# A change to a kernel

A Trainium2 kernel in Tile for eight cores. Each change is traced through the code before it is run; then its result is given, and at the end why.

## The reference

~~~python
import math
import jax, jax.numpy as jnp
from jax import lax
import numpy as np
D_MODEL = 1024
BATCH = 1
SEQ = 1024
DEPTH = 2
HEAD_DIM = 64
D_ATTN = D_MODEL // 2
ATTN_HEADS = D_ATTN // HEAD_DIM
Q_BLOCK = 128
D_CONV = D_MODEL // 4
CONV_K = 3
D_POOL = D_MODEL // 4
POOL_WINDOWS = (2, 4, 8, 16)
POOL_GROUPS = len(POOL_WINDOWS)
POOL_GROUP_DIM = D_POOL // POOL_GROUPS
POOL_OUT_DIM = D_MODEL // POOL_GROUPS
N_BRANCHES = 3
D_FF = -(-8 * D_MODEL // (3 * 256)) * 256
EPS = 1e-6
IN_SIZES = (D_ATTN, D_ATTN, D_ATTN, ATTN_HEADS, D_CONV, D_CONV, D_CONV, D_POOL, N_BRANCHES * D_MODEL)
D_IN = sum(IN_SIZES)
IN_SPLITS = tuple(int(v) for v in np.cumsum(IN_SIZES)[:-1])
kernel_name = "fox_conv_pool_gated_hybrid"
def rmsnorm(x, g):
    xf = x.astype(jnp.float32)
    y = xf * lax.rsqrt(jnp.mean(xf * xf, axis=-1, keepdims=True) + EPS)
    return (y * g.astype(jnp.float32)).astype(x.dtype)
def forgetting_attention(q, k, v, logf):
    S = q.shape[2]
    c = jnp.cumsum(logf, axis=-1)
    scale = HEAD_DIM ** -0.5
    outs = []
    for i in range(S // Q_BLOCK):
        q0, q1 = i * Q_BLOCK, (i + 1) * Q_BLOCK
        qb = q[:, :, q0:q1]
        kb = k[:, :, :q1]
        vb = v[:, :, :q1]
        logits = jnp.einsum('bhqd,bhkd->bhqk', qb, kb, preferred_element_type=jnp.float32) * scale
        logits = logits + (c[:, :, q0:q1, None] - c[:, :, None, :q1])
        causal = (q0 + jnp.arange(Q_BLOCK))[:, None] >= jnp.arange(q1)[None, :]
        logits = jnp.where(causal, logits, -jnp.inf)
        p = jax.nn.softmax(logits, axis=-1)
        outs.append(jnp.einsum('bhqk,bhkd->bhqd', p.astype(vb.dtype), vb))
    return jnp.concatenate(outs, axis=2)
def short_conv_mixer(u, b_gate, c_gate, w):
    S = u.shape[1]
    z = c_gate * u
    zp = jnp.pad(z, ((0, 0), (CONV_K - 1, 0), (0, 0)))
    conv = w[0] * zp[:, 0:S]
    for j in range(1, CONV_K):
        conv = conv + w[j] * zp[:, j:j + S]
    return b_gate * conv
def pooling_mixer(u, w_grp, scale):
    Bsz, S, _ = u.shape
    uf = u.astype(jnp.float32)
    cs = jnp.cumsum(uf, axis=1)
    t = jnp.arange(S, dtype=jnp.float32)
    groups = []
    for g, w in enumerate(POOL_WINDOWS):
        sl = slice(g * POOL_GROUP_DIM, (g + 1) * POOL_GROUP_DIM)
        csg = cs[:, :, sl]
        lagged = jnp.pad(csg[:, :S - w], ((0, 0), (w, 0), (0, 0)))
        counts = jnp.minimum(t + 1.0, float(w))[None, :, None]
        groups.append((csg - lagged) / counts - uf[:, :, sl])
    d = jnp.stack(groups, axis=2).astype(u.dtype)
    out = jnp.einsum('bsgc,gcd->bsgd', d, w_grp).reshape(Bsz, S, D_MODEL)
    return out * scale
def setup_float32(seed: int = 0) -> dict:
    key = jax.random.key(0)
    ks = jax.random.split(key, 16)
    nrm = lambda k, shape, fan_in: jax.random.normal(k, shape, jnp.float32) * (fan_in ** -0.5)
    return {
        "x": jax.random.normal(ks[0], (BATCH, SEQ, D_MODEL), jnp.float32),
        "norm_mix_g": 1.0 + 0.02 * jax.random.normal(ks[1], (DEPTH, D_MODEL), jnp.float32),
        "w_in": nrm(ks[2], (DEPTH, D_MODEL, D_IN), D_MODEL),
        "forget_b": jax.random.uniform(ks[3], (DEPTH, ATTN_HEADS), jnp.float32, 2.0, 5.0),
        "q_norm_g": 1.0 + 0.02 * jax.random.normal(ks[4], (DEPTH, HEAD_DIM), jnp.float32),
        "k_norm_g": 1.0 + 0.02 * jax.random.normal(ks[5], (DEPTH, HEAD_DIM), jnp.float32),
        "w_attn_out": nrm(ks[6], (DEPTH, D_ATTN, D_MODEL), D_ATTN),
        "conv_w": nrm(ks[7], (DEPTH, CONV_K, D_CONV), CONV_K),
        "w_conv_out": nrm(ks[8], (DEPTH, D_CONV, D_MODEL), D_CONV),
        "pool_w": nrm(ks[9], (DEPTH, POOL_GROUPS, POOL_GROUP_DIM, POOL_OUT_DIM), POOL_GROUP_DIM),
        "pool_scale": 1.0 + 0.1 * jax.random.normal(ks[10], (DEPTH, D_MODEL), jnp.float32),
        "w_o": nrm(ks[11], (DEPTH, D_MODEL, D_MODEL), D_MODEL),
        "norm_ffn_g": 1.0 + 0.02 * jax.random.normal(ks[12], (DEPTH, D_MODEL), jnp.float32),
        "w_ffn_in": nrm(ks[13], (DEPTH, D_MODEL, 2 * D_FF), D_MODEL),
        "w_ffn_out": nrm(ks[14], (DEPTH, D_FF, D_MODEL), D_FF),
    }
def reference_float32(x, norm_mix_g, w_in, forget_b, q_norm_g, k_norm_g, w_attn_out, conv_w,
              w_conv_out, pool_w, pool_scale, w_o, norm_ffn_g, w_ffn_in, w_ffn_out):
    Bsz, S, _ = x.shape
    def heads(t):
        return t.reshape(Bsz, S, ATTN_HEADS, HEAD_DIM).transpose(0, 2, 1, 3)
    for l in range(DEPTH):
        h = rmsnorm(x, norm_mix_g[l])
        proj = h @ w_in[l]
        q, k, v, f_logit, cx, cb, cc, px, gate_logit = jnp.split(proj, IN_SPLITS, axis=-1)
        qh = rmsnorm(heads(q), q_norm_g[l])
        kh = rmsnorm(heads(k), k_norm_g[l])
        vh = heads(v)
        logf = jax.nn.log_sigmoid((f_logit + forget_b[l]).astype(jnp.float32)).transpose(0, 2, 1)
        a = forgetting_attention(qh, kh, vh, logf).transpose(0, 2, 1, 3).reshape(Bsz, S, D_ATTN)
        y_attn = a @ w_attn_out[l]
        y_conv = short_conv_mixer(cx, cb, cc, conv_w[l]) @ w_conv_out[l]
        y_pool = pooling_mixer(px, pool_w[l], pool_scale[l])
        g = jax.nn.sigmoid(gate_logit).reshape(Bsz, S, N_BRANCHES, D_MODEL)
        merged = g[:, :, 0] * y_attn + g[:, :, 1] * y_conv + g[:, :, 2] * y_pool
        x = x + merged @ w_o[l]
        h = rmsnorm(x, norm_ffn_g[l])
        gt, up = jnp.split(h @ w_ffn_in[l], 2, axis=-1)
        x = x + (jax.nn.silu(gt) * up) @ w_ffn_out[l]
    return x
_drawn_inputs = setup_float32
def setup_float32(seed=0):
    import zlib
    import numpy as np
    out = dict(_drawn_inputs(seed))
    spreads = {}
    factors = {'q_norm_g': 8.0, 'k_norm_g': 8.0, 'norm_ffn_g': 3.173}
    for name, (base, spread) in spreads.items():
        noise = np.random.default_rng([zlib.crc32(name.encode()), seed]).standard_normal(out[name].shape)
        drawn = base * np.exp(spread * noise) if base else spread * noise
        out[name] = __import__('jax').numpy.asarray(drawn.astype(out[name].dtype))
    for name, factor in factors.items():
        out[name] = (out[name] * factor).astype(out[name].dtype)
    return out
def setup_inputs():
    return {k: jnp.asarray(v).astype(jnp.bfloat16) for k, v in setup_float32(0).items()}
def reference(**inputs):
    out = reference_float32(**{k: v.astype(jnp.float32) for k, v in inputs.items()})
    return jax.tree.map(lambda v: v.astype(jnp.bfloat16), out)
~~~

## The kernel

This version passes the check below. Parts that the changes do not touch are left out, as marked.

~~~python
import numpy as np
import ml_dtypes
from concourse import mybir
import concourse.bass as bass
BF = mybir.dt.bfloat16
F32 = mybir.dt.float32
FH = mybir.dt.float16
I32 = mybir.dt.int32
AF = mybir.ActivationFunctionType
ALU = mybir.AluOpType
AX = mybir.AxisListType
EPS = 1e-6
GROUPS = [list(range(8))]
def input_shard_spec():
    ax = ("core_a", "core_b", "hbm")
    return {
        "forget_b": (None, ax),
        "conv_w": (None, None, ax),
    }
def _consts():
    i = np.arange(128)
    ident = np.eye(128)
    triu = (i[:, None] <= i[None, :]).astype(np.float64)
    sh1 = (i[None, :] == i[:, None] + 1).astype(np.float64)
    sh2 = (i[None, :] == i[:, None] + 2).astype(np.float64)
    co1 = (i[None, :] == i[:, None] + 1 - 128).astype(np.float64)
    co2 = (i[None, :] == i[:, None] + 2 - 128).astype(np.float64)
    mask = np.where(i[None, :] > i[:, None], -1e30, 0.0)
    ones = np.ones((128, 128))
    base = np.concatenate([ident, triu, sh1, sh2, co1, co2, mask, ones], axis=1)
    bands = np.zeros((8, 128, 384))
    for core in range(8):
        w = (2, 4, 8, 16)[core // 2]
        d = i[None, :] - i[:, None]
        cur = np.where((d >= 0) & (d < w), 1.0 / w, 0.0) - ident
        dp = i[None, :] + 128 - i[:, None]
        prev = np.where((dp >= 0) & (dp < w), 1.0 / w, 0.0)
        cnt = np.minimum(i + 1, w)[None, :]
        first = np.where((d >= 0) & (d < w), 1.0 / cnt, 0.0) - ident
        bands[core] = np.concatenate([cur, prev, first], axis=1)
    return base.astype(ml_dtypes.bfloat16), bands.astype(ml_dtypes.bfloat16)
def kernel(tc, ins, outs):
    nc = tc.nc
    out = outs[0]
    base_np, bands_np = _consts()
    base_d = nc.inline_tensor(base_np, name="cbase")
    bands_d = nc.inline_tensor(bands_np, name="cbands")
    from collections import deque
    from contextlib import ExitStack
    es = ExitStack()
    W = es.enter_context(tc.sbuf_pool(name="w", bufs=1))
    P = es.enter_context(tc.sbuf_pool(name="p", bufs=1))
    PS = es.enter_context(tc.psum_pool(name="ps", bufs=1))
    pid = nc.sync.partition_id()
    dma = nc.sync.dma_start
    last_pe = [None]
    def matmul(*a, **k):
        last_pe[0] = nc.tensor.matmul(*a, **k)
        return last_pe[0]
    def transpose(*a):
        last_pe[0] = nc.tensor.transpose(*a)
        return last_pe[0]
    def bank(name, dt=F32):
        return PS.tile([128, 512 if dt == F32 else 1024], dt, name=name, tag="b", bufs=8)
    pend = deque()
    def after(inst, on):
        tc.add_manual_dep(inst.ins, on.ins.name,
                          mybir.DependencyInfo(mybir.DependencyClass.Sync, mybir.DependencyReason.DATA), reason="pace")
    budget = [-2.0]
    hold = [False]
    flying = []
    share = [0.9]
    def pace(us):
        if not pend:
            budget[0] = min(budget[0], 0.0)
            return
        budget[0] = min(budget[0] + us * share[0], 2.5)
        while pend and budget[0] >= pend[0][0] and not hold[0]:
            cost, fn, _ = pend.popleft()
            budget[0] -= cost
            i = fn()
            if last_pe[0] is not None:
                after(i, last_pe[0])
            if cost > 0.6:
                if len(flying) >= 2:
                    after(i, flying[-2])
                flying.append(i)
    def quiet(on):
        hold[0] = on
    late = {}
    def need(*key):
        while any(p[2] == key for p in pend):
            i = pend.popleft()[1]()
            if last_pe[0] is not None:
                after(i, last_pe[0])
        for fn in late.pop(key, []):
            i = fn()
            if last_pe[0] is not None:
                after(i, last_pe[0])
    def flush():
        while pend:
            pend.popleft()[1]()
    SU = W.tile([128, 24, 1024], BF, name="SU", tag="wfo")
    for i in range(4):
        dma(out=SU[:, i, :], in_=ins["x"][0, i * 128:(i + 1) * 128, :])
    X0 = SU[:, 10, :]
    CB = W.tile([128, 8, 128], BF, name="CB")
    cbv = base_d[:, :].rearrange("p (a b) -> p a b", a=8)
    nc.scalar.dma_start(out=CB[:, 0, :], in_=cbv[:, 0, :])
    ident, triu, sh1, sh2, co1, co2, maskn, ones = [CB[:, i, :] for i in range(8)]
    gvec = W.tile([128, 4, 8], BF, name="gvec")
    gvf = W.tile([128, 4, 8], F32, name="gvf")
    def load_g(i):
        src = ins["norm_mix_g" if i < 2 else "norm_ffn_g"][i % 2].rearrange("(k p) -> p k", p=128)
        late["g", i] = [lambda: nc.vector.tensor_copy(gvf[:, i, :], gvec[:, i, :])]
        return dma(out=gvec[:, i, :], in_=src)
    dma(out=gvec[:, 0, :], in_=ins["norm_mix_g"][0].rearrange("(k p) -> p k", p=128))
    wt = {}
    bands = W.tile([128, 3, 128], BF, name="bands")
    def load_weights(l, which):
        wi = ins["w_in"]
        def cols(off, n):
            return wi[l, :, bass.ds(pid * n + off, n)].rearrange("(k p) f -> p k f", p=128)
        def q(us, **kw):
            pend.append((us, lambda: dma(**kw), (which, l)))
        if which == "tok":
            t = W.tile([128, 8, 321], BF, name=f"wtok{l}", tag="wtok")
            sm = W.tile([128, 4], BF, name=f"sm{l}", tag="sm")
            cw = W.tile([128, 3, 32], BF, name=f"cw{l}", tag="cw")
            smf = W.tile([128, 2], F32, name=f"smf{l}", tag="smf")
            for j in range(3):
# ... lines 132 to 136 left out
            q(0.05, out=sm[64:128, 1:2], in_=ins["k_norm_g"][l].rearrange("(p o) -> p o", o=1))
            q(0.05, out=sm[:, 2:3], in_=ins["forget_b"][l:l + 1, :].broadcast_to([128, 1]))
            q(0.2, out=cw[:], in_=ins["conv_w"][l:l + 1].broadcast_to([128, 3, 32]))
            late["tok", l] = [
                lambda: nc.vector.scalar_tensor_tensor(out=smf[64:128, 0:1], in0=sm[64:128, 0:1], scalar=0.125,
# ... lines 142 to 144 left out
        elif which == "gate":
            t = W.tile([128, 3, 8, 128], BF, name=f"wg{l}", tag="wg")
# ... lines 147 to 149 left out
        elif which == "mix":
            pw = pwt[0:64]
            sc = W.tile([64, 1024], BF, name=f"psc{l}", tag="psc")
            cv = W.tile([128, 2, 1024], BF, name=f"wc{l}", tag="wc")
            a = W.tile([128, 4, 1024], BF, name=f"wa{l}", tag="wa")
            o = W.tile([128, 8, 1024], BF, name=f"wo{l}", tag="wo")
            pend.append((0.4, lambda: dma(out=pw, in_=ins["pool_w"][l].rearrange("g p f -> p g f")), ("pool", l)))
            pend.append((0.2, lambda: dma(out=sc[:], in_=ins["pool_scale"][l:l + 1, :].broadcast_to([64, 1024])), ("pool", l)))
            late["pool", l] = [lambda: nc.vector.tensor_tensor(
                out=pw, in0=pw, in1=sc[:].rearrange("p (g f) -> p g f", g=4), op=ALU.mult)]
# ... lines 160 to 167 left out
        elif which == "fi":
            t = W.tile([128, 8, 704], BF, name=f"wfi{l}", tag="wfi")
            def fcols(off, n):
                return ins["w_ffn_in"][l, :, bass.ds(pid * 352 + off, n)].rearrange("(k p) f -> p k f", p=128)
# ... lines 172 to 177 left out
        elif which == "fo":
            t = W.tile([128, 8, 3, 1024], BF, name=f"wfo{l}", tag="wfo")
# ... lines 180 to 183 left out
            for r in (0, 4):
                pend.append((1.7, lambda r=r: dma(out=t[0:96, r:r + 3, 2, :],
                                                  in_=src[r:r + 3, 256:352, :].rearrange("r p d -> p r d")), ("fo2", l)))
                pend.append((0.6, lambda r=r: dma(out=t[96:128, r:r + 3, 2, :],
                                                  in_=src[r + 3, 256:352, :].rearrange("(b p) d -> p b d", b=3)), ("fo2", l)))
            wt["fo", l] = t
    xT = [W.tile([128, 8, 64], F32, name=f"xT{c}") for c in range(2)]
    kaug = W.tile([98, 1024], FH, name="kaug")
    qaug = W.tile([98, 1024], FH, name="qaug")
    Tt = [W.tile([128, 4, 194], BF, name=f"T{c}") for c in range(2)]
    nc.gpsimd.memset(qaug[64:96, :], 0.0)
    nc.gpsimd.memset(qaug[64:66, :], 32.0)
    nc.gpsimd.memset(kaug[64:96, :], 0.0)
    nc.gpsimd.memset(kaug[96:98, :], -32.0)
    for c in range(2):
        nc.gpsimd.memset(Tt[c][:, :, 0:2], 1.0)
    pwt = W.tile([128, 4, 256], BF, name="pw")
    Dt = [W.tile([128, 4, 64], BF, name=f"Dk{c}") for c in range(2)]
    ct = W.tile([128, 4, 98], FH, name="ct")
    att = W.tile([128, 4, 128], BF, name="att")
    nc.vector.memset(ct[:], 0.0)
    nc.vector.memset(pwt[64:128], 0.0)
    for c in range(2):
        nc.vector.memset(Dt[c][64:128], 0.0)
    nc.vector.memset(att[:, :, 0:64], 0.0)
    idh = W.tile([128, 128], FH, name="idh")
    nc.vector.tensor_copy(idh[:], ident)
    actp = [W.tile([128, 3, 8, 64], BF, name=f"actp{c}") for c in range(2)]
    Zt = [W.tile([128, 5, 32], BF, name=f"Z{c}") for c in range(2)]
    nc.gpsimd.memset(Zt[0][:, 0, :], 0.0)
    opened = []
    def exchange(dst, src, stream, **pat):
        want = 1 if opened else 24
        opened.append(stream)
        with tc.collective(replica_groups=GROUPS, shared_outs=[dst], sems=want, stream=stream) as cc:
            recv = cc.sems[0]
            inc = cc.remote_dma_broadcast_einops(dst, src, remote_sem=recv, **pat)
            cc.wait_inc(recv, inc, acquire=[dst])
            return cc.last_trigger
    def allgather(dst, src, stream):
        return exchange(dst, src, stream, repeat="R p f -> S p R f")
    def alltoall(dst, src, stream):
        return exchange(dst, src, stream, rearrange="R p S f -> S p R f")
    hello = P.tile([128, 8, 8], BF, name="hello")
    hello_r = P.tile([128, 8, 8], BF, name="hello_r")
    nc.vector.memset(hello[:], 0.0)
    alltoall(hello_r[:], hello[:], "hello")
    hT, NS = {}, {}
    MAGIC = float(0x5F3759DF - 0x40000000 - 0x400000)
    def rsqrt_23(w, y, t):
        V = nc.vector
        V.tensor_scalar(out=y.bitcast(I32), in0=w.bitcast(I32), scalar1=-0.5, scalar2=MAGIC, op0=ALU.mult, op1=ALU.add)
        V.tensor_tensor(out=t, in0=y, in1=y, op=ALU.mult)
        V.tensor_tensor(out=t, in0=t, in1=w, op=ALU.mult)
        V.scalar_tensor_tensor(out=t, in0=t, scalar=5.0 / 3, in1=t, op0=ALU.add, op1=ALU.mult)
        V.scalar_tensor_tensor(out=y, in0=t, scalar=1.25, in1=y, op0=ALU.add, op1=ALU.mult)
    def gather_h(c, h, q):
        H = P.tile([128, 8, 256], FH, name="H", tag=f"H{c}{q}")
        allgather(H[:], h[:, q].rearrange("p t k -> p (t k)"), f"h{c}{q}")
        hT[c, q] = H[:].rearrange("p r (t k) -> p r k t", k=4)
    def hk(c, k):
        return hT[c, k // 4][:, :, k % 4, :]
    def update_norm(c, gi, pos, scale):
        x = xT[c]
        sq = P.tile([128, 8, 64], BF, name="sq", tag=f"sq{c}")
        xg = P.tile([128, 8, 64], F32, name="xg", tag=f"xg{c}")
        for hf in range(2):
            hs = slice(4 * hf, 4 * hf + 4)
            i = nc.vector.scalar_tensor_tensor(out=x[:, hs], in0=pos[hf][:, 0:256].rearrange("p (m t) -> p m t", m=4),
                                           scalar=scale, in1=x[:, hs], op0=ALU.mult, op1=ALU.add)
            nc.scalar.activation(sq[:, hs], x[:, hs], AF.Square)
        need("g", gi)
        for hf in range(2):
            hs = slice(4 * hf, 4 * hf + 4)
            j = nc.vector.tensor_tensor(out=xg[:, hs], in0=x[:, hs], in1=gvf[:, gi, hs].unsqueeze(2).broadcast_to([128, 4, 64]),
                                        op=ALU.mult)
            after(j, i)
        NS[c] = (sq, xg)
    def norm_rest(c):
        sq, xg = NS[c]
        ps = bank("nps")
        for k in range(8):
            matmul(ps[:, 0:64], ones, sq[:, k, :], start=(k == 0), stop=(k == 7))
        w = P.tile([128, 64], F32, name="nv", tag=f"nv{c}")
        y = P.tile([128, 64], F32, name="ny", tag=f"ny{c}")
        t = P.tile([128, 64], F32, name="nt", tag=f"nt{c}")
        nc.vector.tensor_scalar(out=w[:], in0=ps[:, 0:64], scalar1=-0.5 / 1024, scalar2=-0.5 * EPS,
                                op0=ALU.mult, op1=ALU.add)
        rsqrt_23(w[:], y[:], t[:])
        h = P.tile([128, 2, 64, 4], FH, name="h", tag=f"h{c}")
        for q in range(2):
            qs = slice(4 * q, 4 * q + 4)
            HI[0] = nc.vector.scalar_tensor_tensor(out=h[:, q].rearrange("p t k -> p k t"), in0=xg[:, qs], scalar=1.5,
                                           in1=y[:].unsqueeze(1).broadcast_to([128, 4, 64]), op0=ALU.mult, op1=ALU.mult)
            gather_h(c, h, q)
    RXg, RXp, Ut, QN = {}, {}, {}, {}
    QKt = {}
    QNI = [None]
    PT = {}
    def P_tile(c, l, t, part=None):
        wtok, smf = wt["tok", l], wt["smf", l]
        if t == 0 and part != 1:
            QKt[c] = (P.tile([128, 4, 128], F32, name="QK", tag=f"QK{c}"), P.tile([128, 4], F32, name="zf", tag=f"zf{c}"),
                      P.tile([128, 8], F32, name="ssq", tag=f"ssq{c}"))
        T = Tt[c]
# ... lines 289 to 298 left out
        if part != 1:
            nc.vector.tensor_copy(QK[:, t, :], ps[:, 0:128])
            jk = P.tile([128, 64], BF, name="jk", tag="jk", bufs=2)
            for a in range(2):
                nc.scalar.activation(jk[:], QK[:, t, a * 64:a * 64 + 64], AF.Square, accum_out=ssq[:, 2 * t + a:2 * t + a + 1])
        if part != 0:
            nc.vector.tensor_scalar(out=zf[:, t:t + 1], in0=ps[:, 320:321], scalar1=smf[:, 1:2], scalar2=None, op0=ALU.add)
            nc.scalar.activation(T[:, t, 2:194], ps[:, 128:320], AF.Copy)
        pace(1.43)
    def P_post(c, l, early=(), split=False):
        QK, zf, ssq = QKt[c]
        qk = QK[:].rearrange("p t (a d) -> p t a d", a=2)
        V = nc.vector
        az = P.tile([128, 8, 4], F32, name="az", tag=f"az{c}")
        rq = P.tile([128, 3, 8], F32, name="rq", tag=f"rq{c}")
        hl = P.tile([128, 2, 4], BF, name="hl", tag=f"hl{c}")
        cc = ct[:, :, 64:66]
        Ut[c, "c"] = (hl, cc)
        y, t = rq[:, 1, :], rq[:, 2, :]
        i = V.scalar_tensor_tensor(out=az[:, 0, :], in0=zf[:], scalar=-1.0, in1=zf[:], op0=ALU.mult, op1=ALU.max)
        i2 = V.tensor_scalar(out=rq[:, 0, :], in0=ssq[:], scalar1=-0.5 / 64, scalar2=-0.5 * EPS, op0=ALU.mult, op1=ALU.add)
        for j in early:
# ... lines 321 to 325 left out
        def second(fence=None):
# ... lines 327 to 355 left out
            def third():
                V.tensor_copy(hl[:, 0, :], y0)
                qn = P.tile([128, 8, 64], FH, name="qn", tag=f"qn{c}")
                QNI[0] = V.tensor_tensor(out=qn[:].rearrange("p (t a) d -> p t a d", a=2), in0=qk,
                                         in1=y.rearrange("p (t a) -> p t a", a=2).unsqueeze(3).broadcast_to([128, 4, 2, 64]),
                                         op=ALU.mult)
                V.tensor_tensor(out=hl[:, 1, :], in0=y0, in1=hl[:, 0, :], op=ALU.subtract)
                QN[c] = qn
# ... lines 364 to 369 left out
    GP = {}
    def G_conv(c, l, early=()):
        T = Tt[c]
        cw = wt["cw", l]
        Z = Zt[c]
        ZJ = P.tile([128, 3, 5, 32], BF, name="ZJ", tag=f"ZJ{c}")
        Ut[c, "z"] = ZJ
        def first():
            if c == 1:
                nc.vector.tensor_copy(Z[:, 0, :], Zt[0][:, 4, :])
            i = nc.vector.tensor_tensor(out=Z[:, 1:5, :], in0=T[:, :, 66:98], in1=T[:, :, 130:162], op=ALU.mult)
            for j in early:
                after(i, j)
        def tap(j):
            nc.vector.tensor_tensor(out=ZJ[:, j], in0=Z[:], in1=cw[:, j, :].unsqueeze(1).broadcast_to([128, 5, 32]),
                                    op=ALU.mult)
        return [first] + [lambda j=j: tap(j) for j in range(3)]
    HI = [None]
    def run_mid(mid, k, at):
        if isinstance(mid, dict):
            if k in mid:
                mid[k]()
        elif k == at and mid is not None:
            mid()
    def gate(c, l, b, mid=None, at=4, first=False):
        if b == 0:
            GP[c] = P.tile([128, 8, 3, 64], BF, name="gp", tag=f"gp{c}")
        gp = GP[c]
        if True:
            need("gate", l)
            ps = bank("pg")
# ... lines 401 to 408 left out
        if b == 2:
            RXg[c] = P.tile([128, 8, 3, 64], BF, name="RXg", tag=f"RX{c}")
            alltoall(RXg[c][:].rearrange("p r j t -> p r (j t)"), gp[:].rearrange("p r j t -> p r (j t)"), f"g{c}")
    def G_small(c, l, mid=None):
        T = Tt[c]
        ZJ = Ut[c, "z"]
# ... lines 415 to 417 left out
        pc = bank("pc")
        terms = [(pc[:, 0:4], triu, hl[:, i, :]) for i in range(2)]
        for t in range(3):
            for i in range(2):
                terms.append((pc[:, t + 1:4], ones, hl[:, i, t:t + 1].broadcast_to([128, 3 - t])))
        if c == 1:
            hla = Ut[0, "c"][0]
            for t in range(4):
                for i in range(2):
                    terms.append((pc[:, 0:4], ones, hla[:, i, t:t + 1].broadcast_to([128, 4])))
        for i, (o, m, r_) in enumerate(terms):
            matmul(o, m, r_, start=(i == 0), stop=(i == len(terms) - 1))
        if mid is not None:
            mid()
        pt = bank("pqk", FH)
        qn = QN[c]
        for t in range(4):
            transpose(pt[:, t * 128:(t + 1) * 128], qn[:, 2 * t:2 * t + 2, :].rearrange("p a d -> p (a d)"), idh[:])
        def conv():
            pz = bank("pz")[:, 0:128]
            terms = [(ident, 2, 1), (sh1, 1, 1), (co1, 1, 0), (sh2, 0, 1), (co2, 0, 0)]
            for i, (m, j, o) in enumerate(terms):
                matmul(pz, m, ZJ[:, j, o:o + 4, :].rearrange("p t d -> p (t d)"), start=(i == 0), stop=(i == 4))
            Ut[c] = U = P.tile([128, 4, 32], BF, name="U", tag=f"U{c}")
            nc.vector.tensor_tensor(out=U[:], in0=pz.rearrange("p (t d) -> p t d", t=4), in1=T[:, :, 98:130], op=ALU.mult)
        if mid is None:
            conv()
        pace(1.2)
        nc.scalar.activation(qaug[0:64, sl], pt[0:64, 0:512], AF.Copy)
        nc.vector.tensor_scalar(out=cc[:, :, 0], in0=pc[:, 0:4], scalar1=1.0 / 32, scalar2=None, op0=ALU.mult)
        nc.vector.scalar_tensor_tensor(out=cc[:, :, 1], in0=pc[:, 0:4], scalar=1.0 / 32, in1=cc[:, :, 0],
                                       op0=ALU.mult, op1=ALU.subtract)
        nc.vector.tensor_scalar(out=kaug[0:64, sl], in0=pt[64:128, 0:512], scalar1=smf[64:128, 0:1], scalar2=None,
                                op0=ALU.mult)
        return conv
    def G_pr(c):
        pr = bank("pr")
        for t in range(4):
            matmul(pr[0:66, t * 128:(t + 1) * 128], ct[:, t, 0:66], idh[:], start=True, stop=True)
        nc.scalar.activation(kaug[64:66, c * 512:(c + 1) * 512], pr[64:66, :], AF.Copy)
    TS, PP, MX, PAY = {}, {}, {}, {}
    MHI = [None]
    def T_S(c, t, first=None):
        np_ = c + 1
        if t == 0:
            MX[c] = P.tile([128, 4, 2], F32, name="mx", tag=f"mx{c}")
        mx = MX[c]
        g = c * 4 + t
        for i in range(np_):
            n = (t + 1) * 128 if i == c else 512
            S = bank("S")
            last = i == c
            matmul(S[:, 0:n], qaug[0:66, g * 128:(g + 1) * 128], kaug[0:66, 512 * i:512 * i + n], start=True, stop=not last)
            if last:
                matmul(S[:, n - 128:n], ident, maskn, start=False, stop=True)
            red = nc.vector.reduce_max(mx[:, t, i:i + 1], S[:, 0:n], axis=AX.X)
            if first is not None:
                after(red, first)
        pace(0.5)
        if t < 3:
            return
        if c == 1:
            nc.vector.tensor_tensor(out=mx[:, :, 0], in0=mx[:, :, 0], in1=mx[:, :, 1], op=ALU.max)
        mh = ct[:, :, 96:98]
        nc.vector.tensor_scalar(out=mh[:, :, 0], in0=mx[:, :, 0], scalar1=1.0 / 32, scalar2=None, op0=ALU.mult)
        MHI[0] = nc.vector.scalar_tensor_tensor(out=mh[:, :, 1], in0=mx[:, :, 0], scalar=1.0 / 32, in1=mh[:, :, 0],
                                                op0=ALU.mult, op1=ALU.subtract)
    MT = [None]
    def T_mT(c, vector=False):
        sl = slice(c * 512, (c + 1) * 512)
        pm = bank("pm")
        for t in range(4):
            matmul(pm[0:98, t * 128:(t + 1) * 128], ct[:, t, :], idh[:], start=True, stop=True)
        if vector:
            nc.vector.tensor_copy(qaug[96:98, sl], pm[96:98, :])
        else:
            MT[0] = nc.scalar.activation(qaug[96:98, sl], pm[96:98, :], AF.Copy)
    def T_ST(c, blocks):
        if blocks[0] == 0:
            TS[c] = P.tile([128, 8, 512], FH, name="EB", tag="EB")
        EB = TS[c]
        for b in blocks:
            q0 = max(0, b - 4 * c) * 128
            S = bank("ST")
            diag = b >= 4 * c
            matmul(S[:, q0:512], kaug[:, b * 128:(b + 1) * 128], qaug[:, c * 512 + q0:c * 512 + 512],
                   start=True, stop=not diag)
            if diag:
                matmul(S[:, q0:q0 + 128], maskn, ident, start=False, stop=True)
            nc.scalar.activation(EB[:, b, q0:512], S[:, q0:512], AF.Exp)
            pace(0.4)
    def T_side(c):
        T, U = Tt[c], Ut[c]
        pp = bank("pside")
        for t in range(4):
            g = c * 4 + t
            ts = slice(t * 128, (t + 1) * 128)
            matmul(pp[0:32, ts], U[:, t, :], ident, start=True, stop=True)
            if g == 0:
                matmul(pp[32:64, ts], T[:, 0, 162:194], bands[:, 2, :], start=True, stop=True)
            else:
                pv = Tt[(g - 1) // 4][:, (g - 1) % 4, 162:194]
                matmul(pp[32:64, ts], T[:, t, 162:194], bands[:, 0, :], start=True, stop=False)
                matmul(pp[32:64, ts], pv, bands[:, 1, :], start=False, stop=True)
        PAY[c] = pa = P.tile([128, 8, 64], BF, name="pa", tag=f"pa{c}")
        RXp[c] = P.tile([128, 8, 64], BF, name="RXp", tag=f"RXp{c}")
        nc.scalar.activation(pa[0:64], pp[0:64].rearrange("p (s t) -> p s t", s=8), AF.Copy)
        alltoall(RXp[c][0:64], pa[0:64], f"q{c}")
    def T_pv(c, tiles):
        if tiles[0] == 0:
            PP[c] = (bank("ppay"), P.tile([128, 4], F32, name="rs", tag=f"rs{c}"),
                     att[:, :, 64:128])
        pp, rs, at = PP[c]
        EB = TS[c]
        for t in tiles:
            g = c * 4 + t
            for b in range(g + 1):
                matmul(pp[:, t * 65:t * 65 + 65], EB[:, b, t * 128:(t + 1) * 128], Tt[b // 4][:, b % 4, 1:66],
                       start=(t == tiles[0] and b == 0), stop=(t == tiles[-1] and b == g))
        a, n = tiles[0], len(tiles)
        pv = pp[:, a * 65:(a + n) * 65].rearrange("p (t d) -> p t d", t=n)
        nc.vector.reciprocal(rs[:, a:a + n], pv[:, :, 0])
        nc.vector.tensor_tensor(out=at[:, a:a + n, :], in0=pv[:, :, 1:65],
                                in1=rs[:, a:a + n].unsqueeze(2).broadcast_to([128, n, 64]), op=ALU.mult)
    def T_out(c, half=False):
        pp = bank("pat")
        a = 64 if half else 0
        for t in range(4):
            matmul(pp[a:128, t * 128:(t + 1) * 128], att[:, t, a:128], ident, start=True, stop=True)
        pa = PAY[c]
        nc.scalar.activation(pa[64:128], pp[64:128].rearrange("p (s t) -> p s t", s=8), AF.Copy)
        alltoall(RXp[c][64:128], pa[64:128], f"p{c}")
    MS = {}
    LD = {}
    def M_load(c, l):
        need("pool", l)
        RP = RXp[c]
        Uk = P.tile([128, 2, 64], BF, name="Uk", tag=f"Uk{c}")
        Dk = Dt[c]
        nc.vector.tensor_copy(Dk[0:32], RP[32:64, 0::2, :])
        nc.vector.tensor_copy(Dk[32:64], RP[32:64, 1::2, :])
        for r in range(4):
            last = nc.vector.tensor_copy(Uk[32 * r:32 * r + 32], RP[0:32, r::4, :])
        LD[c] = (Uk, Dk)
        return last
    def M_yload(c):
        RP = RXp[c]
        Ak = P.tile([128, 4, 64], BF, name="Ak", tag=f"Ak{c}")
        nc.vector.tensor_copy(Ak[0:64], RP[64:128, 0::2, :])
        last = nc.vector.tensor_copy(Ak[64:128], RP[64:128, 1::2, :])
        LD[c, "a"] = Ak
        return last
    def M_c(c, l, first=None, between=None):
        need("mix", l)
        RG = RXg[c]
# ... lines 573 to 575 left out
        for hf in range(2):
            ycp = bank("ycp")
            for mm_ in range(4):
                m = hf * 4 + mm_
                o = slice(64 + mm_ * 128, 128 + mm_ * 128)
                matmul(ycp[:, o], wt["p", l][:, m // 2, (m % 2) * 128:(m % 2) * 128 + 128], Dk[:, m // 2, :],
                       start=True, stop=True)
            for mm_ in range(4):
                m = hf * 4 + mm_
# ... lines 585 to 588 left out
            m2 = P.tile([128, 4, 2, 64], BF, name="m2", tag="m2", bufs=2)
            i = nc.vector.scalar_tensor_tensor(out=m2[:], in0=RG[:, hs, 1:3, :], scalar=1.0,
                                               in1=ycp[:].rearrange("p (m b t) -> p m b t", b=2, m=4),
                                               op0=ALU.add, op1=ALU.mult)
            if first is not None:
                after(i, first)
                first = None
            m2s.append(m2)
            pace(0.5)
            if between is not None and hf == 0:
                between()
        MS[c][0].extend(m2s)
        return i
    MYL = [None]
    def M_y(c, l):
        RG = RXg[c]
        Ak = LD[c, "a"]
        mss = []
        for hf in range(2):
            m2 = MS[c][0][hf]
            ms = P.tile([128, 4, 64], BF, name="ms", tag=f"mg{hf}")
            nc.vector.tensor_tensor(out=ms[:], in0=m2[:, :, 0], in1=m2[:, :, 1], op=ALU.add)
            mss.append(ms)
        for hf in range(2):
# ... lines 613 to 619 left out
            m0 = P.tile([128, 4, 64], BF, name="m0", tag="m0", bufs=2)
# ... lines 621 to 623 left out
            mg = P.tile([128, 4, 64], BF, name="mh", tag=f"mf{hf}")
# ... lines 625 to 627 left out
    def M_o(c, l):
        mgs = MS[c][1]
        pos = [bank("po0"), bank("po1")]
        for hf in range(2):
            for m in range(8):
                for k in range(4):
                    matmul(pos[m // 4][:, (m % 4) * 64:(m % 4) * 64 + 64],
                           wt["o", l][:, hf * 4 + k, m * 128:(m + 1) * 128], mgs[hf][:, k, :],
                           start=(hf == 0 and k == 0 and m % 4 == 0),
                           stop=(hf == 1 and k == 3 and m % 4 == 3))
        update_norm(c, 2 + l, pos, 0.5)
        pace(2.1)
    RF, FINS = {}, {}
    FB = {}
    def F_first(c, l, mid=None):
        need("fi", l)
        w = wt["fi", l]
        pss = [bank("pgt"), bank("pup")]
        for q in range(2):
            for h in range(2):
                for k in range(4 * q, 4 * q + 4):
                    matmul(pss[h][:], w[:, k, 384 * h:384 * h + 128], hk(c, k), start=(k == 0), stop=(k == 7))
                    run_mid(mid, 8 * q + 4 * h + k % 4, None)
                pace(1.05)
        F_half(c, l, 0, 0, ps=pss[0])
        F_half(c, l, 0, 1, ps=pss[1])
    def F_half(c, l, j, h, mid=None, at=5, first=None, ps=None):
        n = 128 if j < 2 else 96
        ap = actp[c][:, j]
        def up(p, s_, ps_):
            rows, cs = p
            nc.vector.scalar_tensor_tensor(out=ap[rows, cs], in0=s_.rearrange("p (s t) -> p s t", t=64), scalar=0.5,
                                           in1=ps_.rearrange("p (s t) -> p s t", t=64), op0=ALU.mult, op1=ALU.mult)
        need("fi", l)
        w = wt["fi", l]
        done = ps is not None
        if not done:
            ps = bank("pup" if h else "pgt")
        for k in range(0 if done else 8):
            st = dict(start=(k == 0), stop=(k == 7))
            if h == 0:
                matmul(ps[:], w[:, k, j * 128:j * 128 + 128], hk(c, k), **st)
            elif j < 2:
                matmul(ps[:], w[:, k, 384 + j * 128:512 + j * 128], hk(c, k), **st)
            else:
                for q in range(2):
                    matmul(ps[q * 64:q * 64 + 64, 0:256], w[:, k, 640:704], hk(c, k)[:, 4 * q:4 * q + 4, :], **st)
            run_mid(mid, k, at)
        if not done:
            pace(1.05 if h and j == 2 else 2.1)
        if h == 0:
            th = P.tile([128, 512], BF, name="th", tag="th", bufs=2)
            i = nc.scalar.activation(th[0:n], ps[0:n], AF.Tanh, scale=0.5)
            if done and MT[0] is not None:
                after(i, MT[0])
            s = P.tile([128, 512], F32, name="s", tag="s", bufs=2)
            i = nc.vector.scalar_tensor_tensor(out=s[0:n], in0=th[0:n], scalar=1.0, in1=ps[0:n], op0=ALU.add, op1=ALU.mult)
            if first is not None:
                after(i, first[0])
            FB[c] = s
# ... lines 688 to 691 left out
        if j < 2:
            up((slice(0, 128), slice(0, 8)), s[:], ps[:])
        else:
            for q in range(2):
                up((slice(0, 64), slice(4 * q, 4 * q + 4)), s[0:64, 256 * q:256 * q + 256], ps[q * 64:q * 64 + 64, 0:256])
        RF[c, j] = P.tile([128, 8, 64], BF, name="RF", tag=f"RF{c}{j}")
        alltoall(RF[c, j][0:n], ap[0:n], f"f{c}{j}")
    OB = {}
    PK = [None]
    def pack_rows(c):
        R2 = RF[c, 2]
        for b in range(3):
            PK[0] = nc.scalar.activation(R2[96:128, b::4, :], R2[32 * b:32 * b + 32, 3::4, :], AF.Copy)
            after(PK[0], last_pe[0])
    def O_last(c, j, p, rs, mid=None, at=3):
# ... lines 707 to 709 left out
        if j == 0:
            for i in range(2):
                for h in range(2):
                    matmul(pf[h * 64:h * 64 + 64, i * 128:i * 128 + 128], XB[c][:, 4 * h + 2 * p + i, :],
                           ident, start=(i == 0), stop=False)
        for r in rs:
            for h in range(2):
                f0 = h * 512 + p * 256
                matmul(pf[h * 64:h * 64 + 64, 0:256], RF[c, j][:, r, :], wt["fo", 1][:, r, j, f0:f0 + 256],
                       start=False, stop=(j == 2 and r == 6))
            run_mid(mid, 10 * p + r, at)
        pace(1.05)
        if j == 2 and c == 1:
            final_send(c, p)
    def O_part(c, l, j, mid=None, at=3):
        if j == 0:
            OB[c] = [bank("pf0"), bank("pf1")]
        pfs = OB[c]
        need("fo" if j < 2 else "fo2", l)
        if j == 0:
            pack_rows(c)
        rs = range(8) if j < 2 else (0, 1, 2, 4, 5, 6)
        if l == 1:
            O_last(c, j, 0, rs, mid, at)
# ... lines 734 to 744 left out
            update_norm(c, 1, pfs, 1.0)
    XB = {}
    def split_x(c):
        XB[c] = xb = P.tile([128, 8, 64], BF, name="xb", tag=f"xg{c}")
        after(nc.scalar.activation(xb[:], xT[c][:], AF.Copy), PK[0] if c == 1 else MHI[0])
    def final_send(c, p):
        pf = OB[c][p]
        fo = P.tile([128, 256], BF, name="fo", tag=f"fo{c}{p}")
        i = nc.vector.tensor_copy(fo[:, 0:128], pf[:, 0:128])
        k = nc.scalar.activation(fo[:, 128:256], pf[:, 128:256], AF.Copy)
        if c == 0:
            after(i, last_pe[0])
            after(k, last_pe[0])
        FIN = P.tile([128, 8, 256], BF, name="FIN", tag=f"H{c}{p}")
        allgather(FIN[:], fo[:], f"h{c}{p}")
        for h in range(2):
            eng = nc.sync if h == 0 or c == 0 else nc.scalar
            f0 = h * 512 + p * 256
            eng.dma_start(out=out[0, c * 512:(c + 1) * 512, f0:f0 + 256].rearrange("(r t) f -> t r f", t=64),
                          in_=FIN[h * 64:h * 64 + 64])
    load_weights(0, "tok")
    flush()
    for c in range(2):
        dma(out=X0[c * 64:(c + 1) * 64, :], in_=ins["x"][0, bass.ds(pid * 64 + c * 512, 64), :])
    dma(out=CB[:, 1:8, :], in_=cbv[:, 1:8, :])
    load_weights(0, "gate")
    flush()
    dma(out=bands[:], in_=bands_d[bass.ds(pid, 1), :, :].rearrange("o p (a b) -> p (o a) b", a=3))
    ss = P.tile([128, 5, 4], F32, name="ss", tag="ss")
    def rstd(a, n):
        w = ss[:, a:a + n, 1]
        nc.vector.tensor_scalar(out=w, in0=ss[:, a:a + n, 0], scalar1=-0.5 / 1024, scalar2=-0.5 * EPS,
                                op0=ALU.mult, op1=ALU.add)
        rsqrt_23(w, ss[:, a:a + n, 2], ss[:, a:a + n, 3])
    def diag(i):
        dg = P.tile([128, 128], FH, name="dg", tag="dg", bufs=4)
        nc.vector.tensor_scalar(out=dg[:], in0=ident, scalar1=ss[:, i, 2:3], scalar2=1.5, op0=ALU.mult, op1=ALU.mult)
        return dg
    def in_order(*engines):
        return tc.manual_schedule(engines=set(engines))
    warm = bank("warm")
    for i in range(17):
        matmul(warm[0:98, 0:392], ct[:, 0, :], ct[:].rearrange("p a b -> p (a b)"), start=True, stop=True)
    DVE = mybir.EngineType.DVE
    ACT = mybir.EngineType.Activation
    dgs = []
    for q in range(2):
        HA = P.tile([128, 8, 256], FH, name="H", tag=f"H0{q}")
        hT[0, q] = HA[:].rearrange("p r (t k) -> p r k t", k=4)
    with in_order(DVE):
        for i in range(4):
            if i == 1:
                nc.vector.tensor_tensor_reduce(SU[:, 11, :], SU[:, i, :], SU[:, i, :], 1.0, 0.0, ALU.mult, ALU.add, ss[:, i, 0:1])
            else:
                nc.scalar.activation(SU[:, 9, :], SU[:, i, :], AF.Square, accum_out=ss[:, i, 0:1])
            if i % 2:
                rstd(i - 1, 2)
                dgs += [diag(i - 1), diag(i)]
            if i == 1:
                nc.vector.tensor_copy(gvf[:, 0, :], gvec[:, 0, :])
        for i in range(4):
            for q in range(2):
                ptn = bank("ptn")
                pv = ptn[:].rearrange("p (r k t) -> p r k t", r=2, k=4)
                for k in range(4):
                    matmul(pv[:, :, k, :], SU[:, i, (4 * q + k) * 128:(4 * q + k + 1) * 128], dgs[i][:], start=True, stop=True)
                dst = hT[0, q][:, 2 * i:2 * i + 2, :, :]
                if q:
                    nc.vector.tensor_tensor(out=dst, in0=pv, op=ALU.mult,
                                            in1=gvf[:, 0, 4:8].unsqueeze(1).unsqueeze(3).broadcast_to([128, 2, 4, 64]))
                else:
                    for k in range(4):
                        nc.scalar.activation(dst[:, :, k, :], pv[:, :, k, :], AF.Copy, scale=gvf[:, 0, k:k + 1])
    def start_B():
        rstd(4, 1)
        dg = diag(4)
        ptn = bank("ptnB")
        for k in range(8):
            matmul(ptn[:, k * 64:(k + 1) * 64], X0[:, k * 128:(k + 1) * 128], dg[:, 64:128], start=True, stop=True)
        h = P.tile([128, 2, 64, 4], FH, name="h", tag="h1")
        for q in range(2):
            qs = slice(4 * q, 4 * q + 4)
            i = nc.vector.tensor_tensor(out=h[:, q].rearrange("p t k -> p k t"), in0=ptn[:].rearrange("p (k t) -> p k t", k=8)[:, qs],
                                        in1=gvec[:, 0, qs].unsqueeze(2).broadcast_to([128, 4, 64]), op=ALU.mult)
            after(QNI[0], i)
            gather_h(1, h, q)
        pt0 = bank("px0", BF)
        for k in range(8):
            transpose(pt0[:, k * 128:(k + 1) * 128], X0[:, k * 128:(k + 1) * 128], ident)
        for c in range(2):
            nc.scalar.activation(xT[c][:], pt0[:].rearrange("p (k t) -> p k t", k=8)[:, :, c * 64:(c + 1) * 64], AF.Copy)
    A, B = 0, 1
    for i in range(1, 4):
        pend.append((0.45, lambda i=i: load_g(i), ("g", i)))
    load_weights(0, "mix")
    load_weights(0, "fi")
    load_weights(0, "fo")
    def back_half(l):
        if l == 0:
            gate(B, l, 2, mid={2: lambda: norm_rest(A), 5: lambda: G_pr(B)}, first=True)
        else:
            gate(B, l, 2, mid={1: lambda: G_pr(B), 4: lambda: T_side(B)}, first=True)
        if l == 0:
            load_weights(1, "tok")
# ... lines 849 to 851 left out
        if l == 0:
            T_side(B)
        quiet(False)
        F_first(A, l, mid={11: lambda: T_mT(B)})
        T_ST(B, range(4))
        if l == 1:
            split_x(A)
        F_half(A, l, 1, 0, mid=lambda: T_ST(B, range(4, 8)), at=1)
        quiet(True)
        F_half(A, l, 1, 1, mid=lambda: T_pv(B, range(4)), at=3)
        T_out(B)
        ld = M_load(B, l)
        M_c(B, l, first=ld)
        quiet(False)
        M_yload(B)
        F_half(A, l, 2, 0, first=MYL, mid=lambda: M_y(B, l), at=7)
        quiet(True)
        F_half(A, l, 2, 1)
        M_o(B, l)
        O_part(A, l, 0, mid={10 if l else 3: lambda: norm_rest(B)})
        if l == 0:
            load_weights(1, "mix")
        O_part(A, l, 1)
        quiet(False)
        O_part(A, l, 2)
    sched = tc.manual_schedule(engines={mybir.EngineType.PE})
# ... lines 878 to 885 left out
    def start_B_quiet():
        start_B()
        quiet(True)
# ... lines 889 to 976 left out
~~~

## The check

Each version is built for the chip and then run in the instruction-level simulator with its race detector on. The run must end, and the outputs must be finite and agree with the reference within bounds. A version can fail by a data race, a semaphore race, a deadlock, NaN or inf, wrong values, a read of memory that it has not written, or a refusal by the build. The simulator fills memory that was never written with NaN and refuses most reads of bytes that still belong to an earlier tile. Tile gives a tile its slot at its first write; tiles of one tag take their slots in the order in which the code first writes them, while other ready work may be reordered; a deadlock over slots is found when the kernel is built. The race detector takes semaphore waits and drains, with what follows from them, as order. Queue order serves between TensorE's matmuls and transposes, except in the row-tile case below; on another engine it does not order a compute instruction's write after an earlier compute instruction's read, whatever the distance. It also counts as data races, when nothing orders them, two engines on one PSUM bank and 32-partition quadrant, reads included; two matmuls from different row tiles of one tiling mode into one bank and quadrant; and two Pool instructions in which different Q7 cores both read or both write the same 16 partitions, the cores being counted from each operand's start partition. A wait on an engine's compute instruction covers its earlier compute instructions. Most reads of SBUF or PSUM bytes last written under another tensor's name are refused, padding included.

## Change 1, to the kernel above

~~~diff
--- before.py
+++ after.py
@@ -25,9 +25,8 @@
     sh2 = (i[None, :] == i[:, None] + 2).astype(np.float64)
     co1 = (i[None, :] == i[:, None] + 1 - 128).astype(np.float64)
     co2 = (i[None, :] == i[:, None] + 2 - 128).astype(np.float64)
-    mask = np.where(i[None, :] > i[:, None], -1e30, 0.0)
     ones = np.ones((128, 128))
-    base = np.concatenate([ident, triu, sh1, sh2, co1, co2, mask, ones], axis=1)
+    base = np.concatenate([ident, triu, sh1, sh2, co1, co2, ones], axis=1)
     bands = np.zeros((8, 128, 384))
     for core in range(8):
         w = (2, 4, 8, 16)[core // 2]
@@ -104,10 +103,10 @@
     for i in range(4):
         dma(out=SU[:, i, :], in_=ins["x"][0, i * 128:(i + 1) * 128, :])
     X0 = SU[:, 10, :]
-    CB = W.tile([128, 8, 128], BF, name="CB")
-    cbv = base_d[:, :].rearrange("p (a b) -> p a b", a=8)
+    CB = W.tile([128, 7, 128], BF, name="CB")
+    cbv = base_d[:, :].rearrange("p (a b) -> p a b", a=7)
     nc.scalar.dma_start(out=CB[:, 0, :], in_=cbv[:, 0, :])
-    ident, triu, sh1, sh2, co1, co2, maskn, ones = [CB[:, i, :] for i in range(8)]
+    ident, triu, sh1, sh2, co1, co2, ones = [CB[:, i, :] for i in range(7)]
     gvec = W.tile([128, 4, 8], BF, name="gvec")
     gvf = W.tile([128, 4, 8], F32, name="gvf")
     def load_g(i):
@@ -206,6 +205,14 @@
     for c in range(2):
         nc.vector.memset(Dt[c][64:128], 0.0)
     nc.vector.memset(att[:, :, 0:64], 0.0)
+    mrow = W.tile([128, 512], BF, name="mrow")
+    nc.gpsimd.memset(mrow[:], 0.0)
+    nc.gpsimd.affine_select(out=mrow[:, 384:512], in_=mrow[:, 384:512], pattern=[[-1, 128]], compare_op=ALU.is_ge,
+                            fill=-1e30, base=0, channel_multiplier=1)
+    mcap = W.tile([128, 128], FH, name="mcap")
+    nc.gpsimd.memset(mcap[:], 60000.0)
+    nc.gpsimd.affine_select(out=mcap[:], in_=mcap[:], pattern=[[1, 128]], compare_op=ALU.is_ge,
+                            fill=0.0, base=0, channel_multiplier=-1)
     idh = W.tile([128, 128], FH, name="idh")
     nc.vector.tensor_copy(idh[:], ident)
     actp = [W.tile([128, 3, 8, 64], BF, name=f"actp{c}") for c in range(2)]
@@ -467,10 +474,12 @@
             n = (t + 1) * 128 if i == c else 512
             S = bank("S")
             last = i == c
-            matmul(S[:, 0:n], qaug[0:66, g * 128:(g + 1) * 128], kaug[0:66, 512 * i:512 * i + n], start=True, stop=not last)
+            matmul(S[:, 0:n], qaug[0:66, g * 128:(g + 1) * 128], kaug[0:66, 512 * i:512 * i + n], start=True, stop=True)
             if last:
-                matmul(S[:, n - 128:n], ident, maskn, start=False, stop=True)
-            red = nc.vector.reduce_max(mx[:, t, i:i + 1], S[:, 0:n], axis=AX.X)
+                red = nc.vector.tensor_tensor_reduce(S[:, 0:n], S[:, 0:n], mrow[:, 512 - n:512], 1.0, -3e38,
+                                                     ALU.add, ALU.max, mx[:, t, i:i + 1])
+            else:
+                red = nc.vector.reduce_max(mx[:, t, i:i + 1], S[:, 0:n], axis=AX.X)
             if first is not None:
                 after(red, first)
         pace(0.5)
@@ -499,13 +508,15 @@
         for b in blocks:
             q0 = max(0, b - 4 * c) * 128
             S = bank("ST")
-            diag = b >= 4 * c
-            matmul(S[:, q0:512], kaug[:, b * 128:(b + 1) * 128], qaug[:, c * 512 + q0:c * 512 + 512],
-                   start=True, stop=not diag)
-            if diag:
-                matmul(S[:, q0:q0 + 128], maskn, ident, start=False, stop=True)
+            matmul(S[:, q0:512], kaug[:, b * 128:(b + 1) * 128], qaug[:, c * 512 + q0:c * 512 + 512], start=True, stop=True)
             nc.scalar.activation(EB[:, b, q0:512], S[:, q0:512], AF.Exp)
             pace(0.4)
+            if b == 4 * c + 2:
+                flat = EB[:].rearrange("p b q -> p (b q)")[:, 2048 * c:2048 * c + 1920]
+                dg = flat.rearrange("p (b q) -> p b q", q=640)[:, :, 0:128]
+                nc.vector.tensor_tensor(out=dg, in0=dg, in1=mcap[:].unsqueeze(1).broadcast_to([128, 3, 128]), op=ALU.min)
+            elif b == 4 * c + 3:
+                nc.vector.tensor_tensor(out=EB[:, b, 384:512], in0=EB[:, b, 384:512], in1=mcap[:], op=ALU.min)
     def T_side(c):
         T, U = Tt[c], Ut[c]
         pp = bank("pside")
@@ -766,7 +777,7 @@
     flush()
     for c in range(2):
         dma(out=X0[c * 64:(c + 1) * 64, :], in_=ins["x"][0, bass.ds(pid * 64 + c * 512, 64), :])
-    dma(out=CB[:, 1:8, :], in_=cbv[:, 1:8, :])
+    dma(out=CB[:, 1:7, :], in_=cbv[:, 1:7, :])
     load_weights(0, "gate")
     flush()
     dma(out=bands[:], in_=bands_d[bass.ds(pid, 1), :, :].rearrange("o p (a b) -> p (o a) b", a=3))
~~~

### Trace

1. The hunks, in order.
   - `_consts`: `mask` goes, so `base` has seven 128-column blocks.
   - `CB`: `[128, 7, 128]`, with `a=7` and seven names; `maskn` goes.
   - New W tiles: `mrow` `[128, 512]` BF and `mcap` `[128, 128]` FH, filled by Pool memsets and `affine_select`.
   - `T_S`: the mask matmul into S goes. The diagonal part uses `tensor_tensor_reduce`, in place on a bank of tag "b", with `mrow`.
   - `T_ST`: the mask matmul goes. Two DVE `min` operations on `EB` with `mcap` are added.
   - The bulk constant load becomes `CB[:, 1:7, :]`.

2. Do the constants still land under the right names? The concatenation is ident, triu, sh1, sh2, co1, co2, ones: 7 × 128 = 896 columns. `cbv` splits them with `a=7`, b = 128. Block 0 is loaded on the scalar queue and blocks 1 to 6 by the later `dma`. The names unpack from `range(7)`, so `ones` is block 6. Every block is written before use, under CB. The printed code has no remaining read of `maskn`. The indices agree.

3. Is `mrow` the right mask? The Pool memset zeroes all 512 columns. The select then works on 384:512 with value 0 + 1·p − 1·j and keeps the element where p − j >= 0.
   - p = 0: only j = 0 is kept, and j = 1..127 become −1e30.
   - p = 64: j = 0..64 are kept.
   - p = 127: everything is kept.
   - In `T_S` the stationary operand is `qaug`, so partitions are queries and columns are keys; the old mask was −1e30 for column > row. The two match.

4. Does the slice `mrow[:, 512 - n:512]` line up with S? For t = 0, n = 128 gives 384:512, all triangle. For t = 1, n = 256 gives 256:512, with 128 zeros and then the triangle. For t = 3, n = 512 gives 0:512. The triangle always covers S columns n−128..n. For c = 1, i = 0, `last` is false and plain `reduce_max` reads 512 columns. Aligned.

5. Is the new reduce legal, and does it give the max? The argument order matches the startup call: out, in0, in1, scale, initial, op0, op1, accumulator. Here it is (S + mrow), folded with max from −3e38, which fp32 holds. One tensor input is PSUM and the other SBUF; the Trainium skill's PSUM page allows VectorE at most one PSUM tensor input. The output is fp32 in PSUM, a 4-byte write. The accumulator `mx[:, t, i:i + 1]` is F32. The SBUF tensor input starts at partition 0. The masked sum is about −1e30 and never wins, since the diagonal itself is kept.

6. Could the in-place write to S race? PE's one matmul into S now has start and stop both true, and the DVE instruction depends on it through the tile. Nobody reads S afterwards; the next use of the slot waits for its release, which depends on all accessors. `after(red, first)` still receives an instruction in both branches. Closed.

7. Is `mcap` the right triangle for `T_ST`? There the stationary operand is `kaug`, so partitions are keys and columns are queries. The select value is −p + j, kept at 60000 where j >= p, else 0.
   - p = 0: all queries keep 60000.
   - p = 127: only j = 127 does.
   - 60000 = 32 × 1875, exact in fp16. Correct orientation.

8. Does the strided view hit the diagonals? One partition of `EB` is 8 × 512 = 4096 elements.
   - c = 0: flat 0:1920, in three runs of 640, first 128 of each: 0..127 (block 0, queries 0..127), 640..767 (block 1, columns 128..255), 1280..1407 (block 2, columns 256..383).
   - c = 1: it starts at 2048, block 4, and covers the same diagonals in blocks 4, 5 and 6.
   - The last diagonal is handled at b = 4c+3 on 384:512.
   - For b < 4c nothing needs a mask.
   - The gaps of the view, which hold unwritten columns below `q0`, are not in the AP, so their NaN is not read.

9. Are the mins ordered between Exp and PV? Blocks 4c..4c+2 are written by ACT before the b = 4c+2 min in trace order, and the split calls `range(4)` and `range(4, 8)` share `TS[c]`. The DVE read and write on EB depend on those ACT writes. `T_pv` then reads EB as the stationary operand, and it is traced after the last `T_ST` for B; A's calls are left out. Tile supplies the semaphores. No new allocation enters tag EB, and the PE order only loses matmuls, so no slot cycle appears.

10. Are the Pool instructions safe among themselves? All four span partitions 0..127 from start 0, so core k keeps the same 16 partitions in each; a memset and its select touch the same bytes with the same cores, and Tile tracks that dependence. No PSUM operand is involved.

11. What do the unmasked exponentials hold? Logits are q·k with norm gains near 8 each and scale 0.125, so the spread is about 8·8·8·0.125 = 64. The row maximum covers allowed keys only. For early queries of a block a forbidden key can exceed it by far more than 11, fp16's exponential limit, and even by more than 88, fp32's. So `AF.Exp` can write inf into EB outside the triangle. Does it reach the output? `min(inf, 0)` = 0, and `min` makes no NaN, where a multiply by 0 would. Allowed entries have exponent near or below 0, so 60000 does not bind. PE sees only zeros and ordinary values. The outputs stay finite; whether an intermediate inf is itself reported depends on the simulator, and the stated condition is on the outputs.

12. Is there a DVE neighbour hazard? Both SBUF inputs of each min start at partition 0, in the same quadrant. `reciprocal` reads PSUM written after the mins via PE. Nothing is left open.

13. Space: CB shrinks by 256 bytes per partition, `mrow` adds 1024 and `mcap` 256. Net growth is 1 KiB; the total cannot be formed from the printed lines.

14. Weighing: layouts, masks, operand rules and ordering all close. The riskiest new access is the EB min over possible infs, closed for the outputs by `op=ALU.min` with 0 before `T_pv`. The remaining doubt is a report of inf on the way. The forecast is a pass, with that as the main alternative.

Verdict before the run: it passes the check (chance of passing: 62 in 100).

### Result

The version produced NaN or inf.

~~~text
concourse.bass_interp.WorkerFailure: Worker process crashed during simulation: 1 (exit code 1), 2 (exit code 1), 3 (exit code 1), 4 (exit code 1), 5 (exit code 1), 6 (exit code 1), 7 (exit code 1), 8 (exit code 1)
Worker 1 raised bass_rust.NonfiniteError: dt.float32@ST_653_set:[[512, 128], [1, 512]]_acted has 48 nonfinite elements, 0.0732421875%
(The other workers' errors are in this exception's `raised`, and on stderr.)
~~~

## Trying a fix

Step 11 found this fault: the 48 nonfinite elements of 128 × 512 in ST_653's "_acted" value are its exponentials above fp32's 88, at b = 4c. Forbidden logits must be capped before every diagonal `AF.Exp`; `min` into S does that and replaces the late EB masks.

~~~diff
--- before.py
+++ after.py
@@ -213,5 +213,5 @@
     nc.gpsimd.memset(mcap[:], 60000.0)
     nc.gpsimd.affine_select(out=mcap[:], in_=mcap[:], pattern=[[1, 128]], compare_op=ALU.is_ge,
-                            fill=0.0, base=0, channel_multiplier=-1)
+                            fill=-60000.0, base=0, channel_multiplier=-1)
     idh = W.tile([128, 128], FH, name="idh")
     nc.vector.tensor_copy(idh[:], ident)
@@ -510,12 +510,8 @@
             S = bank("ST")
             matmul(S[:, q0:512], kaug[:, b * 128:(b + 1) * 128], qaug[:, c * 512 + q0:c * 512 + 512], start=True, stop=True)
+            if b >= 4 * c:
+                nc.vector.tensor_tensor(out=S[:, q0:q0 + 128], in0=S[:, q0:q0 + 128], in1=mcap[:], op=ALU.min)
             nc.scalar.activation(EB[:, b, q0:512], S[:, q0:512], AF.Exp)
             pace(0.4)
-            if b == 4 * c + 2:
-                flat = EB[:].rearrange("p b q -> p (b q)")[:, 2048 * c:2048 * c + 1920]
-                dg = flat.rearrange("p (b q) -> p b q", q=640)[:, :, 0:128]
-                nc.vector.tensor_tensor(out=dg, in0=dg, in1=mcap[:].unsqueeze(1).broadcast_to([128, 3, 128]), op=ALU.min)
-            elif b == 4 * c + 3:
-                nc.vector.tensor_tensor(out=EB[:, b, 384:512], in0=EB[:, b, 384:512], in1=mcap[:], op=ALU.min)
     def T_side(c):
         T, U = Tt[c], Ut[c]
~~~

Forbidden logits become at most -60000, exact in fp16, so Exp gives 0; allowed logits stay below the 60000 cap. The min takes one PSUM and one SBUF input and writes fp32; Tile orders PE, DVE and ACT on the bank. No space is added, and T_pv still reads each block only after its mask. The remaining risk is a slot or ordering fault around the extra DVE step in left-out scheduling, or one hidden by the early stop. Chance of passing: 86 in 100.

The patched version passed the check.

The pass confirms that capping S before Exp leaves no nonfinite exponential, and that the outputs stay in bounds; the patched version was not run on a chip. The fault is cured and the mask stays off PE. Given up are the batched `min` on `EB`, so four `min` operations replace two for each `c`, and the diagonal `Exp` running ahead of the DVE mask. The printed code shows no other exponential to mend.

## Why change 1 failed

The rule that decides comes from the message: a nonfinite fp32 result of the activation is refused where it is formed, whatever a later instruction does to it. Before the change, `matmul(S[:, q0:q0 + 128], maskn, ident, start=False, stop=True)` put −1e30 on forbidden keys before Exp, so no overflow could form there.

Only the check objects, as far as the printed code shows: `min(inf, 0.0)` is 0 before `T_pv` reads `EB`. This was not run on a chip, and it assumes how ScalarE converts an overflow to fp16 and how VectorE takes the min of inf.

The trace in hindsight. Step 11 found the overflow and then closed it on the wrong test: "The outputs stay finite; whether an intermediate inf is itself reported depends on the simulator, and the stated condition is on the outputs." The check also lists "NaN or inf" among the ways a version fails, without limiting it to the outputs, so an inf on the way could already count. Step 14 repeated the closure by `op=ALU.min`.

Step 11's figure of 64 is a standard deviation: with normalised 64-element heads and gains near 8 on each side, the product gives about 8·64·0.125 = 64. A gap above 88 over the allowed maximum is then well within reach for early queries, where few keys compete, and there are thousands of forbidden entries in each diagonal block. That made the inf very likely, not a side doubt. The order in the printed `T_ST`, Exp first and `min` after, showed it before the run. Step 7's orientation of the triangle holds, and the patched version still rests on it.

To carry over. When a causal mask is moved from before an exponential to after it, bound the unmasked argument against the allowed-only maximum; an inf formed at the exponential fails this check even if a later `min` removes it.
